# A change to a kernel

A Trainium2 kernel in Tile. Each change is traced through the code before it is run; then its result is given, and at the end why.

## The inputs

From the reference program:

~~~python
D_MODEL = 2048
BATCH = 1
SEQ = 256
DEPTH = 1
CTX_LEN = 256
GRID_W = 64
HEAD_DIM = 64
N_Q_HEADS = D_MODEL // (2 * HEAD_DIM)
N_KV_HEADS = N_Q_HEADS // 4
ATTN_WIDTH = N_Q_HEADS * HEAD_DIM
KV_WIDTH = N_KV_HEADS * HEAD_DIM
POOL_WINDOWS = (2, 4, 8, 16)
POOL_GROUPS = len(POOL_WINDOWS)
POOL_WIDTH = D_MODEL - ATTN_WIDTH
POOL_GROUP_DIM = POOL_WIDTH // POOL_GROUPS
MIX_WIDTH = ATTN_WIDTH + POOL_WIDTH
IN_WIDTH = ATTN_WIDTH + 2 * KV_WIDTH + POOL_WIDTH
D_FF = 4 * D_MODEL
WINDOW = 128
BLOCK = 128
ROPE_BASE = 10000.0
N_MOD = 6
EPS = 1e-6
NEG_INF = -1e30
HEAD_DIM_2 = 128
N_HEADS = 4
BRANCH_WIDTH = N_HEADS * HEAD_DIM_2
N_BRANCHES = 4
DIFF_DIM = HEAD_DIM_2 // 2
IDX_HEADS = 16
IDX_DIM = 64
TOPK_MAX = 256
DILATED_CONFIGS = ((128, 1), (512, 4), (2048, 16))
N_BUCKETS = 32
MAX_DISTANCE = 2048
BLOCK_Q = 128
RMS_EPS = 1e-6
N_BIAS_HEADS = 3 * N_HEADS
QKV_COLS = 3 * BRANCH_WIDTH
IN_OFFSETS = tuple(int(o) for o in np.cumsum(IN_SIZES)[:-1])
def setup_inputs(seed=0):
    out = dict(first_inputs(seed))
    for name, value in second_inputs(seed + 1).items():
        if name != "x":
            out[name + "_2"] = value
    return out
def setup_inputs(seed=0):
    import zlib
    import numpy as np
    out = dict(_drawn_inputs(seed))
    spreads = {}
    factors = {'ctx': 2.785,
     'norm_attn_w': 8.0,
     'norm_mlp_w': 4.705,
     'attn_sink': 8.0,
     'diff_lq1_2': 200.0,
     'diff_lk1_2': 6.645,
     'diff_lq2_2': 45.368,
     'diff_lk2_2': 14.811,
     'diff_subln_w_2': 4.587}
    for name, (base, spread) in spreads.items():
        noise = np.random.default_rng([zlib.crc32(name.encode()), seed]).standard_normal(out[name].shape)
        drawn = base * np.exp(spread * noise) if base else spread * noise
        out[name] = jnp.asarray(drawn.astype(out[name].dtype))
    for name, factor in factors.items():
        out[name] = (out[name] * factor).astype(out[name].dtype)
    return out
~~~

## The kernel

This version passes the check below. Parts that the changes do not touch are left out, as marked.

~~~python
from collections import deque
from contextlib import ExitStack
import concourse.bass as bass
import concourse.tile as tile
from concourse import mybir
from concourse._compat import with_exitstack
FP32 = mybir.dt.float32
F32R = mybir.dt.float32r
AF = mybir.ActivationFunctionType
OP = mybir.AluOpType
AX = mybir.AxisListType
PSUM = bass.MemoryType.PSUM
DRAM = bass.MemoryType.DRAM
D = 2048
T = 256
EPS = 1e-6
NEG = -1e30
LOWEST = -3e38
TAKEN = -3.4e38
RAW, RAW_EXTRA = 3, 2
CTX_AT = "u0"
FILL, ADA_IN, ADA_POOL, ADA_REST = 4, 10, 4, 1
KINDS3 = ("n", "v") * 7 + ("n", "n")
LP1, LAG, LAGK = 1.2, 3, 2
RATES = (1.2, 1.2, 1.2, 1.0)
C1_COS, C1_SIN, C1_SEL, C1_N = 0, 128, 256, 258
C2_TRI, C2_CNT, C2_CAUSAL, C2_SCORE, C2_N = 0, 256, 512, 768, 1024
Z0, GATE0, DSA0, IDXQ0, IDXK0, FOX0, FOXF0, DIFF0, DIL0 = 0, 2048, 10240, 11776, 12800, 12880, 14416, 14420, 15956
@with_exitstack
def two_blocks_kernel(ctx: ExitStack, tc: tile.TileContext, I, out: bass.AP):
    nc = tc.nc
    ctx.enter_context(tc.manual_schedule())
    V, S, G, PE = nc.vector, nc.scalar, nc.gpsimd, nc.tensor
    const = ctx.enter_context(tc.tile_pool(name="const", bufs=1))
    raw_p = ctx.enter_context(tc.tile_pool(name="raw", bufs=RAW))
    w_p = ctx.enter_context(tc.tile_pool(name="w", bufs=5))
    xr = ctx.enter_context(tc.tile_pool(name="xr", bufs=8))
    nat = ctx.enter_context(tc.tile_pool(name="nat", bufs=1))
    dram = ctx.enter_context(tc.tile_pool(name="scratch", bufs=1, space=DRAM))
    ps_p = ctx.enter_context(tc.tile_pool(name="ps", bufs=1, space=PSUM))
    banks = {"acc": 4, "ada": 1, "b": 3}
    def bank(shape, name="bk", tag="b"):
        return ps_p.tile(shape, FP32, tag=tag, name=name, bufs=banks[tag])
    def xtile(tag, dt=F32R, shape=(128, 4, 256)):
        return xr.tile(list(shape), dt, tag=tag, name="x" + tag)
    def act(out_, in_, func=AF.Copy, **kw):
        S.activation(out=out_, in_=in_, func=func, **kw)
    def sub_lo(lo, full, hi):
        V.tensor_tensor(out=lo, in0=full, in1=hi.bitcast(FP32), op=OP.subtract)
    def bc(ap, shape):
        return ap.to_broadcast(shape)
    hp, lp, cq = deque(), deque(), deque()
    ctx_on = [False]
    def step(q):
        while q:
            try:
                next(q[0])
                return True
            except StopIteration:
                q.popleft()
        return False
    lp_rate, due = [1.0], [0.0]
    def beside(w):
        due[0] += w
        while due[0] >= 1:
            due[0] -= 1
            step(lp)
    def tick():
        if not step(hp) and ctx_on[0]:
            step(cq)
        beside(lp_rate[0])
    def drain(q):
        while step(q):
            pass
    items, raws, units = [], {}, []
    state = dict(issued=0, up=0, uw=0, hold=None)
    AHEAD = 3
    extra = dict(pool=None, until=0, raw=0, part=0, main=0, sums=(0, 0))
    from_extra, with_issue = {}, {}
    w_units, wtiles = [], {}
    accs = {}
    after_item, g_part = {}, {}
    def add_w(name, parts, kt, n):
        i = len(items)
        items.append(("w", parts, kt, n))
        for h in range(2):
            units.append((i, h))
            w_units.append((i, h))
        return i
    def add_direct(kind, key, k, src):
        i = len(items)
        items.append((kind, key, k, src))
        units.append((i, 0))
        return i
    def issue():
        i = state["issued"]
        if i >= len(items):
            return
        home = None
        if i < extra["until"]:
            home = "raw" if not extra["raw"] else "part" if not extra["part"] and not (
                extra["sums"][0] <= i <= extra["sums"][1]) else None
        if home:
            extra[home] += 1
            from_extra[i] = home
            r = extra["pool"].tile([128, 2048], FP32, tag=home, name="raw", bufs=1)
        elif extra["main"] < RAW:
            extra["main"] += 1
            r = raw_p.tile([128, 2048], FP32, tag="raw", name="raw")
        else:
            return
        state["issued"] += 1
        it = items[i]
        if i in with_issue:
            with_issue.pop(i)()
        if it[0] == "w":
            _, parts, kt, n = it
            v = r[:, 0:kt * n].rearrange("p (k n) -> p k n", k=kt)
            for src, c0, c1 in parts:
                nc.sync.dma_start(v[:, :, c0:c1], src.rearrange("(k p) n -> p k n", p=128))
            raws[i] = v
        elif it[0] == "ak":
            raws[i] = r[:, 0:4 * it[3].shape[1]].rearrange("p (k n) -> p k n", k=4)
            nc.sync.dma_start(raws[i], it[3].rearrange("(k p) n -> p k n", p=128))
        else:
            raws[i] = r.rearrange("p (k n) -> p k n", k=4)
            nc.sync.dma_start(r, it[3])
    def prep():
        if state["up"] >= len(units):
            return
        i, h = units[state["up"]]
        state["up"] += 1
        it = items[i]
        while i not in raws:
            issue()
        r = raws[i]
        if it[0] == "w":
            _, parts, kt, n = it
            kh = kt // 2
            wh = w_p.tile([128, kh, n], F32R, tag="wh", name="wh")
            wl = w_p.tile([128, kh, n], F32R, tag="wl", name="wl")
            src = r[:, h * kh:(h + 1) * kh, :]
            act(wh, src)
            sub_lo(wl, src, wh)
            wtiles[i, h] = (wh, wl)
            state["uw"] += 1
            done = h == 1
        elif it[0] == "av":
            _, key, k, _ = it
            rf = r.rearrange("p k n -> p (k n)")
            c = cst[:, k, 0:1]
            new = key not in g_part
            if new:
                g_part[key] = extra["pool"].tile([128, 2048], FP32, tag="part", name="g_part", bufs=1)
            gp = g_part[key]
            for h_ in range(2):
                s_ = slice(1024 * h_, 1024 * h_ + 1024)
                if new:
                    V.tensor_scalar(gp[:, s_], rf[:, s_], c, None, op0=OP.mult)
                else:
                    V.scalar_tensor_tensor(out=gp[:, s_], in0=rf[:, s_], scalar=c, in1=gp[:, s_], op0=OP.mult, op1=OP.add)
            done = True
        else:
            kind, key, k, _ = it
            n_k = 4 if kind == "ak" else FILL if key == ("g", 5) else 16
            n = r.shape[2]
            if k == 0:
                accs[key] = bank([128, n], "adab", "ada")
            for j in range(4):
                PE.matmul(out=accs[key][32 * j:32 * j + 32, :], lhsT=cst[:, 4 * k + j if kind == "ak" else k, :],
                          rhs=r[:, j, :], start=k == 0, stop=k == n_k - 1 and key not in g_part)
            if k == n_k - 1:
                if key in g_part:
                    gp = g_part.pop(key)
                    for j in range(4):
                        PE.matmul(out=accs[key][32 * j:32 * j + 32, :], lhsT=ones[:, 0:32], rhs=gp[:, 512 * j:512 * j + 512],
                                  start=False, stop=True)
                rows = b1.tile([128, 512], FP32, tag="rows", name="rows", bufs=1)[:, 0:n]
                act(rows, accs.pop(key))
                after_item[key[0]](rows, *key[1:])
            done = True
        if done:
            raws.pop(i)
            extra[from_extra.get(i, "main")] -= 1
            issue()
    w_used = [0]
    def next_kind():
        return items[units[state["up"]][0]][0] if state["up"] < len(units) else None
    def ahead(n=AHEAD):
        while n and state["uw"] < min(w_used[0] + AHEAD, len(w_units)) and not (
                state["hold"] is not None and state["up"] >= state["hold"] and next_kind() != "w"):
            prep()
            n -= 1
    def take(i, h, n=AHEAD):
        w_used[0] += 1
        while (i, h) not in wtiles:
            prep()
        ahead(n)
        return wtiles.pop((i, h))
    def mm3(acc, xs, wh, wl, first, last):
        hi, lo = xs
        PE.matmul(out=acc, lhsT=hi, rhs=wh, start=first, stop=False)
        PE.matmul(out=acc, lhsT=hi, rhs=wl, start=False, stop=False)
        PE.matmul(out=acc, lhsT=lo, rhs=wh, start=False, stop=last)
    def use_item(i, k0, klast, pairs, ticks=True):
        kt = items[i][2]
        kh = kt // 2
        for h in range(2):
            wh, wl = take(i, h)
            for j in range(kh):
                k = k0 + h * kh + j
                for acc, lhs in pairs:
                    mm3(acc, lhs(k), wh[:, j], wl[:, j], k == 0, k == klast)
            if ticks:
                tick()
    def new_acc(n=512):
        return bank([128, n], "acc", "acc")
    def block(idx, lhs, n=512):
        a = [new_acc(n) for _ in range(2)]
        pairs = [(a[t], (lambda k, t=t: lhs(k, t))) for t in range(2)]
        k = 0
        total = sum(items[i][2] for i in idx)
        for i in idx:
            use_item(i, k, total - 1, pairs)
            k += items[i][2]
        return a
    def pair(order, lhs, before=None):
        acc = [[new_acc() for _ in range(2)] for _ in range(2)]
        n = max(g for _, g, _ in order)
        for e, g, i in order:
            if before:
                before(g)
            use_item(i, 4 * g, 4 * n + 3, [(acc[e][t], (lambda k, t=t: lhs(k, t))) for t in range(2)])
        return acc
    def lhs_of(hi, lo):
        def f(k, t):
            s = slice(t * 128, (t + 1) * 128)
            return hi[k // 4][:, k % 4, s], lo[k // 4][:, k % 4, s]
        return f
    def w_block(w, r0, c0, kts=16, n=512):
        return [add_w("w", [(w[r0 + 512 * g:r0 + 512 * (g + 1), c0:c0 + n], 0, n)], 4, n) for g in range(kts // 4)]
    w_ada, w_in, w_out = I["w_ada"][0], I["w_in"][0], I["w_out"][0]
    w_up, w_down = I["w_mlp_up"][0], I["w_mlp_down"][0]
    w_in2, w_out2 = I["w_in_2"][0], I["w_out_2"][0]
    w_br = I["w_branch_2"][0]
    COLS = {"q0": 0, "q1": 512, "kv": 1024, "u0": 1536, "u1": 2048}
    win_blk = {}
    GROUPS = ((0, 2), (2, 2), (4, 4), (8, 4), (12, 4))
    LAST = len(GROUPS) - 1
    def ada_k(chunk, g, k):
        k0, n = GROUPS[g]
        c = chunk * D + k0 * 128
        add_direct("ak", ("col", chunk, g), k, w_ada[512 * k:512 * (k + 1), c:c + n * 128])
    ada_q, KINDS = deque(), []
    for key, chunk in (("g", 2), ("mod", 4), ("mod", 3)):
        for k in range(16):
            ada_q.append(((key, chunk), k, w_ada[128 * k:128 * (k + 1), chunk * D:(chunk + 1) * D]))
            KINDS.append("a" + KINDS3[k])
    def ada_n(n):
        for _ in range(n):
            if ada_q:
                add_direct(KINDS.pop(0) if KINDS else "an", *ada_q.popleft())
    for k in range(4):
        ada_k(0, 0, k)
    for k in range(4):
        ada_k(1, 0, k)
    IN_ORDER = (("q0", "q1", "u0", "u1", "kv"),) * LAST + (("kv", "u0", "u1", "q0", "q1"),)
    for g, (k0, n) in enumerate(GROUPS):
        nxt = [(c, g + 1, k) for c in range(2) for k in range(4)] if g < LAST else []
        for nm in IN_ORDER[g]:
            win_blk[nm, g] = add_w("w", [(w_in[128 * k0:128 * (k0 + n), COLS[nm]:COLS[nm] + 512], 0, 512)], n, 512)
            for _ in range(2):
                if nxt:
                    ada_k(*nxt.pop(0))
                elif g == LAST and len(ada_q) > 48 - ADA_IN:
                    ada_n(1)
    wo_blk = {}
    def add_wo(n, g):
        wo_blk[n, g] = add_w("w", [(w_out[512 * g:512 * (g + 1), 512 * n:512 * n + 512], 0, 512)], 4, 512)
    for n in range(4):
        for g in (2, 3):
            add_wo(n, g)
            ada_n(ADA_POOL)
    for n in (0, 2):
        for g in (0, 1):
            for e in (0, 1):
                add_wo(n + e, g)
                ada_n(ADA_REST)
    assert not ada_q
    up_blk, down_blk, fill_unit = {}, {}, []
    for k in range(16):
        ada_q.append((("g", 5), k, w_ada[128 * k:128 * (k + 1), 5 * D:6 * D]))
    sums = [i for i, it in enumerate(items) if it[0] == "av"]
    extra["sums"] = (sums[0], sums[-1] + 12)
    KINDS.extend(["an"] * FILL + ["av"] * (16 - FILL))
    def wtile(w, r, c):
        return add_w("w", [(w[r:r + 512, c:c + 512], 0, 512)], 4, 512)
    LATE = tuple((e, g) for gs in ((0, 1, 2), (3,)) for e in (0, 1) for g in gs)
    BOTH = tuple((e, g) for g in range(4) for e in (0, 1))
    count = [0]
    for c in range(4):
        for n in range(4):
            up_blk[c, n] = []
            for e, g in BOTH if c + n == 0 else [] if c == 0 and n == 1 else [(0, g) for g in range(4)]:
                up_blk[c, n].append((e, g, wtile(w_up, 512 * g, c * 2048 + (n + e) * 512)))
                if c:
                    count[0] += 1
                    ada_n(count[0] % 2)
                elif n + g + e == 0:
                    fill_unit.append(len(units))
                    ada_n(FILL)
        for n in range(4):
            down_blk[c, n] = [wtile(w_down, c * 2048 + 512 * g, n * 512) for g in range(4)]
    assert not ada_q
    def pair_w(w, r0, c0, c1, order):
        return [(e, g, wtile(w, r0 + 512 * g, (c0, c1)[e])) for e, g in order]
    in2 = {}
    for nm, c0, nb in (("dsa", DSA0, 3), ("sm", 0, 0), ("idx", IDXQ0, 2), ("fox", FOX0, 3), ("diff", DIFF0, 3),
                       ("dil", DIL0, 3), ("z", Z0, 4)):
        if nm == "sm":
            in2["sm"] = [add_w("w", [(w_in2[:, IDXK0:IDXK0 + 80], 0, 80), (w_in2[:, FOXF0:FOXF0 + 4], 80, 84)], 16, 84)]
        else:
            if nm == "dsa":
                in2["dsa", 0] = pair_w(w_in2, 0, c0, c0 + 512, LATE)
            for j in range(2 if nm == "dsa" else 0, nb):
                in2[nm, j] = w_block(w_in2, 0, c0 + 512 * j)
    br_blk = {}
    for n in range(4):
        for b in range(4):
            in2["gate", b, n] = w_block(w_in2, 0, GATE0 + b * D + n * 512)
            br_blk[b, n] = [add_w("w", [(w_br[b, :, n * 512:(n + 1) * 512], 0, 512)], 4, 512)]
    wo2_blk = [pair_w(w_out2, 0, 0, 512, LATE), *(w_block(w_out2, 0, 512 * n) for n in (2, 3))]
    ident = const.tile([128, 128], FP32, name="ident")
    nc.sync.dma_start(ident, I["ident"])
    b1_stack = ctx.enter_context(ExitStack())
    b1 = b1_stack.enter_context(tc.tile_pool(name="b1", bufs=2, reuse_waits="tile"))
    def rows_of(dst, r0, nm, n):
        a = I[nm]
        S.dma_start(dst[r0:r0 + n, :], bass.AP(tensor=a.tensor, offset=a.offset, ap=[[128, n], [1, 128]]))
    crows = b1.tile([32, 128], FP32, name="crows", bufs=1)
    rows_of(crows, 0, "c", 16)
    rows_of(crows, 16, "c_ctx", 16)
    extra.update(pool=b1, until=up_blk[1, 0][0][2])
    for _ in range(2):
        issue()
    xn = nat.tile([128, 2, D], FP32, tag="n1", name="xn")
    cn = nat.tile([128, 2, D], FP32, tag="n2", name="cn")
    def load_x(t):
        def f():
            nc.sync.dma_start(xn[:, t], I["x"][0, t * 128:(t + 1) * 128, :])
        return f
    def load_ctx(t):
        def f():
            nc.sync.dma_start(cn[:, t], I["ctx"][0, t * 128:(t + 1) * 128, :])
        return f
    c1 = b1.tile([128, C1_N], FP32, name="c1", bufs=1)
    vrows = b1.tile([72, 128], FP32, name="vrows", bufs=1)
    brows = b1.tile([96, 128], FP32, name="brows", bufs=1)
    rows_of(brows, 0, "b_ada", 96)
    S.dma_start(c1, I["c1"])
    for r0, nm, n in ((0, "norm_attn_w", 16), (16, "norm_mlp_w", 16), (32, "final_norm_w", 16), (48, "norm_w_2", 16),
                      (64, "pool_scale", 8)):
        rows_of(vrows, r0, nm, n)
    with_issue[2] = load_x(0)
    with_issue[3] = load_x(1)
    with_issue[win_blk["q1", 0]] = load_ctx(0)
    with_issue[win_blk["u0", 0]] = load_ctx(1)
    for _ in range(RAW + RAW_EXTRA - 2):
        issue()
    sink = b1.tile([128, 8, 2, 2], FP32, name="sink", bufs=1)
    a = I["attn_sink"]
    sink1 = b1.tile([128, 16], FP32, name="sink1", bufs=1)
    G.dma_start(sink1, bass.AP(tensor=a.tensor, offset=a.offset, ap=[[0, 128], [1, 16]]))
    gb = {}
    def gate_bias(chunk):
        gb[chunk] = b1.tile([128, 512], FP32, tag="gb", name="gb", bufs=1)
        G.memset(gb[chunk], 0.0)
        a = I["b_ada"]
        for n in range(4):
            G.dma_start(gb[chunk][32 * n:32 * n + 1, :], bass.AP(tensor=a.tensor, offset=a.offset + chunk * D + n * 512,
                                                                 ap=[[512, 1], [1, 512]]))
    ones = const.tile([128, 128], FP32, name="ones")
    G.memset(ones, 1.0)
    half_neg = const.tile([128, 8], FP32, name="half_neg")
    G.memset(half_neg, -0.5)
    warm = b1.tile([128, 1], FP32, name="warm", bufs=1)
    act(warm, half_neg[:, 0:1], AF.Sigmoid)
    bk = bank([128, 32])
    PE.transpose(bk, crows, ident[0:32, 0:32])
    sg = b1.tile([128, 32], FP32, name="sg", bufs=1)
    act(sg, bk, AF.Sigmoid)
    cst = b1.tile([128, 16, 32], FP32, name="cst", bufs=1)
    G.memset(cst, 0.0)
    V.tensor_tensor(out=cst[:, :, 0:2].rearrange("p k c -> p c k"), in0=bk.rearrange("p (c k) -> p c k", c=2),
                    in1=sg.rearrange("p (c k) -> p c k", c=2), op=OP.mult)
    vt = const.tile([128, 72], FP32, name="vt")
    bt = const.tile([128, 96], FP32, name="bt")
    naw, nmw, fnw, nw2, psc = (vt[:, a:b] for a, b in ((0, 16), (16, 32), (32, 48), (48, 64), (64, 72)))
    fnw2c = const.tile([128, 16], FP32, name="fnw2c")
    def vectors():
        bk = bank([128, 4, 128])
        PE.transpose(bk[:, 0, 0:72], vrows, ident[0:72, 0:72])
        PE.transpose(bk[:, 1, 0:96], brows, ident[0:96, 0:96])
        V.tensor_copy(out=vt, in_=bk[:, 0, 0:72])
        V.tensor_copy(out=bt, in_=bk[:, 1, 0:96])
        V.tensor_tensor(out=fnw2c, in0=fnw, in1=nw2, op=OP.mult)
    gate_bias(2)
    identr = b1.tile([128, 128], F32R, name="identr", bufs=1)
    V.tensor_copy(out=identr, in_=ident)
    maskr = b1.tile([128, 2, 128], F32R, name="maskr", bufs=1)
    mask = b1.tile([128, 2, 128], FP32, tag="p", name="mask", bufs=3)
    G.dma_start(mask, I["mask"])
    V.tensor_copy(out=maskr, in_=mask)
    sink8 = b1.tile([128, 8, 2, 2], FP32, name="sink8", bufs=1)
    V.tensor_copy(out=sink, in_=bc(sink1.rearrange("p (a e) -> p a e", e=2)[:, :, None, :], [128, 8, 2, 2]))
    V.tensor_scalar(sink8, sink, 8.0, None, op0=OP.mult)
    def rstd_of(ss, n, name, width=D):
        r = const.tile([128, n], FP32, tag="rstd", name=name, bufs=6)
        V.tensor_scalar(r, ss, 1.0 / width, EPS, op0=OP.mult, op1=OP.add)
        G.tensor_tensor(out=r, in0=r, in1=half_neg[:, 0:n], op=OP.pow)
        return r
    def squares(x2d, ss_col, pool, j=None):
        if j is None:
            j = pool.tile([128, 512], FP32, tag="rm", name="junk")
        act(j, x2d, AF.Square, accum_out=ss_col)
    ss0 = const.tile([128, 4, 4], FP32, name="ss0")
    sum0 = const.tile([128, 4], FP32, name="sum0")
    def first_norm(src, t, i):
        for q in range(4):
            squares(src[:, t, q * 512:(q + 1) * 512], ss0[:, i, q:q + 1], b1)
        V.tensor_reduce(out=sum0[:, i:i + 1], in_=ss0[:, i], axis=AX.X, op=OP.add)
        r = rstd_of(sum0[:, i:i + 1], 1, "rs0")
        V.tensor_scalar(src[:, t], src[:, t], r, None, op0=OP.mult)
    for t in range(2):
        first_norm(xn, t, t)
    def ctx_norm():
        for t in range(2):
            first_norm(cn, t, 2 + t)
            yield
    sh_col = const.tile([128, 16, 2], FP32, name="sh_col")
    sc_col = const.tile([128, 16, 2], FP32, name="sc_col")
    shm_col = const.tile([128, 16], FP32, name="shm_col")
    scm_col = const.tile([128, 16], FP32, name="scm_col")
    hx, hc = [], []
    def scaled(src, hi, lo, sc):
        act(hi, src, scale=sc)
        V.scalar_tensor_tensor(out=lo, in0=src, scalar=sc, in1=hi.bitcast(FP32), op0=OP.mult, op1=OP.subtract)
    def affine(src, hi, lo, pr, k0, sc, sh):
        v = b1.tile([128, 2, 256], FP32, tag="v", name="v")
        for j in range(2):
            k = k0 + 2 * pr + j
            act(v[:, j], src[:, j], AF.Identity, scale=sc[:, k:k + 1], bias=sh[:, k:k + 1])
        act(hi[:, 2 * pr:2 * pr + 2], v)
        sub_lo(lo[:, 2 * pr:2 * pr + 2], v, hi[:, 2 * pr:2 * pr + 2])
    cq.append(ctx_norm())
    def first_cols(rows, chunk, g):
        if chunk == 0:
            colbs[g] = bank([128, 2, 4, 2], "colb")
        hp.append(first_cols_post(rows, chunk, g, colbs[g]))
        if chunk == 1:
            hp.append(h_group(g, 0))
            cq.append(h_group(g, 1))
    def first_cols_post(rows, chunk, g, colb):
        k0, n = GROUPS[g]
        for m in range(n):
            PE.matmul(out=colb[:, chunk, m, :], lhsT=rows[:, m * 128:(m + 1) * 128], rhs=c1[:, C1_SEL:C1_SEL + 2],
                      start=True, stop=True)
        s = slice(k0, k0 + n)
        b = bc(bt[:, 16 * chunk + k0:16 * chunk + k0 + n, None], [128, n, 2])
        if chunk == 0:
            V.tensor_tensor(out=sh_col[:, s], in0=colb[:, 0, 0:n], in1=b, op=OP.add)
        else:
# ... lines 473 to 475 left out
        yield
    def mod_cols(rows, chunk):
        bk = bank([128, 4, 4], "colr")
        for m in range(4):
            PE.matmul(out=bk[:, m, :], lhsT=rows[:, m * 128:(m + 1) * 128], rhs=ident[:, 0:128:32], start=True, stop=True)
        dst = shm_col if chunk == 3 else scm_col
        V.tensor_tensor(out=dst.rearrange("p (j m) -> p m j", j=4), in0=bk,
                        in1=bt[:, 16 * chunk:16 * chunk + 16].rearrange("p (j m) -> p m j", j=4), op=OP.add)
        if chunk == 4:
            V.scalar_tensor_tensor(out=dst, in0=dst, scalar=1.0, in1=nmw, op0=OP.add, op1=OP.mult)
        yield
    g_rows, colbs = {}, {}
    after_item["col"] = first_cols
    after_item["mod"] = lambda rows, chunk: hp.append(mod_cols(rows, chunk))
    def g_done(rows, chunk):
        g_rows[chunk] = rows
        if chunk == 2:
            V.tensor_tensor(out=gb[2], in0=rows, in1=gb[2], op=OP.add)
            g_rows[2] = gb[2]
# ... lines 495 to 509 left out
    def emit_until(i):
        while units[state["up"]][0] < i:
            prep()
    def in_block(nm, g, more=False):
# ... lines 514 to 517 left out
        for h in range(2):
            wh, wl = take(i, h)
            for iw, w in enumerate(who):
                while len(w) < k0 + n:
                    assert step((hp, cq)[iw])
                if h == 0:
                    a += [new_acc() for _ in range(2)]
# ... lines 525 to 547 left out
    while len(hx) < 2:
        step(hp)
    for g in range(LAST):
        for nm in IN_ORDER[g]:
# ... lines 552 to 556 left out
    def rope(ps, nh, t, tag):
        m = b1.tile([128, 512], FP32, tag="rm", name="rm")[:, 0:nh * 64]
# ... lines 559 to 567 left out
        for a in range(nh // 4):
            r = b1.tile([128, 4, 2, 64], FP32, tag=tag, name="dup", bufs=3 if tag == "p" else 2)
# ... lines 570 to 573 left out
    x1 = nat.tile([128, 2, D], FP32, tag="n1", name="x1")
    for t in range(2):
        G.dma_start(x1[:, t], I["x"][0, t * 128:(t + 1) * 128, :])
    KH, KL = [], []
    QS = []
    def dup_t(dst, src):
        PE.transpose(dst, src.rearrange("p b d -> p (b d)"), ident)
    def k_post(j):
# ... lines 582 to 584 left out
        else:
            kr = b1.tile([128, 4, 2, 64], FP32, tag="p", name="dup", bufs=3)
# ... lines 587 to 617 left out
    def pool(a):
# ... lines 619 to 625 left out
        for g in range(2):
# ... lines 627 to 631 left out
            pt = b1.tile([128, 2, 256], FP32, tag="p", name="pt", bufs=3)
# ... lines 633 to 640 left out
                              rhs=pts[g][:, c, :], start=c == 0, stop=c == 1)
            for d in range(2):
                k = 2 * g + d
                scaled(bk[:, d], mx_hi[2 + a][:, k], mx_lo[2 + a][:, k], psc[:, 4 * a + k:4 * a + k + 1])
            if a + g == 2:
                done["pool"] = 1
            yield
    in_block("kv", LAST)
    for _ in range(2):
        KH.append(xtile("R", shape=(128, 2, 512)))
        KL.append(xtile("R", shape=(128, 2, 512)))
    for j in (2, 0, 3, 1):
        hp.append(k_post(j))
    vn = [proj[nm][:, t, 256:512] for nm in ("kv", "kvc") for t in range(2)]
    for a in range(2):
        in_block(f"u{a}", LAST, True)
        hp.append(pool(a))
    in_block("q0", LAST, True)
    QS.append(nat.tile([128, 16, 256], F32R, tag="n2", name="QS"))
    for t in range(2):
        hp.append(q_post(0, t))
    in_block("q1", LAST, True)
    while "pool" not in done:
        step(hp)
    lp.extend(hp)
    hp.clear()
    for t in range(2):
        lp.append(q_post(1, t))
    negm = b1.tile([128, 32], FP32, name="negm", bufs=1)
    psum_ = b1.tile([128, 32], FP32, name="psum_", bufs=1)
    esk = b1.tile([128, 32], FP32, name="esk", bufs=1)
    rcp = b1.tile([128, 32], FP32, name="rcp", bufs=1)
    sinkf, sink8f = (e.rearrange("p a t e -> p (a t e)") for e in (sink, sink8))
    def attn1():
        sb, pb, ob, fin = {}, {}, {}, []
        for u in range(32 + 5):
            if u < 32:
                h, t = 2 * (u // 4) + u % 2, u // 2 % 2
                g = h // 4
                s = bank([128, 512], "s", "acc")
                q = QS[0][:, h, t * 128:(t + 1) * 128]
                PE.matmul(out=s, lhsT=q, rhs=KH[g // 2][:, g % 2, :], start=True, stop=False)
                m = 1 - t
                PE.matmul(out=s[:, m * 128:(m + 1) * 128], lhsT=identr, rhs=maskr[:, t], start=False, stop=False)
                PE.matmul(out=s, lhsT=q, rhs=KL[g // 2][:, g % 2, :], start=False, stop=True)
                mx = b1.tile([128, 1], FP32, tag="mx", name="mx")
                V.tensor_reduce(out=mx, in_=s, axis=AX.X, op=OP.max)
                V.tensor_scalar(negm[:, u:u + 1], mx, sink8f[:, u:u + 1], -0.125, op0=OP.max, op1=OP.mult)
                p = b1.tile([128, 512], FP32, tag="p", name="p", bufs=3)
                act(p, s, AF.Exp, scale=0.125, bias=negm[:, u:u + 1], accum_out=psum_[:, u:u + 1])
                sb[u] = p
                done["scores"] = u == 31
                yield
            w = u - 3
            if 0 <= w < 32 and w % 2 == 1:
                pair_, t = w // 4, w // 2 % 2
                g = pair_ // 2
                if t == 0:
                    ob[pair_] = bank([128, 2, 2, 128], "o")
                for j in range(4):
                    for e in range(2):
                        PE.matmul(out=ob[pair_][64 * e:64 * e + 64, 0, t, :], lhsT=vn[j][:, g * 64:(g + 1) * 64],
                                  rhs=pb[w - 1 + e][:, j, :], start=j == 0, stop=j == 3)
                del pb[w - 1], pb[w]
                if t == 1:
                    c = slice(w - 3, w + 1)
                    V.tensor_tensor(out=esk[:, c], in0=sinkf[:, c], in1=negm[:, c], op=OP.add)
                    act(esk[:, c], esk[:, c], AF.Exp)
                    V.tensor_tensor(out=rcp[:, c], in0=esk[:, c], in1=psum_[:, c], op=OP.add)
                    V.reciprocal(out=rcp[:, c], in_=rcp[:, c])
                    rw = b1.tile([128, 2, 2, 64], FP32, tag="v", name="rw")
                    V.tensor_copy(out=rw, in_=bc(rcp[:, c].rearrange("p (t e) -> p t e", t=2)[:, :, :, None], [128, 2, 2, 64]))
                    o = b1.tile([128, 2, 128], FP32, tag="v", name="o")
                    act(o, ob[pair_][:, 0])
                    fin.append((pair_, rw, o, u))
                yield
            if 0 <= u - 2 < 32:
                p = sb.pop(u - 2)
                bk = bank([128, 4, 128])
                for j in range(4):
                    PE.transpose(bk[:, j, :], p[:, j * 128:(j + 1) * 128], ident)
                pt = b1.tile([128, 4, 128], FP32, tag="pt", name="pt")
                act(pt, bk)
                pb[u - 2] = pt
                yield
            if fin and fin[0][3] < u:
                pair_, rw, o, _ = fin.pop()
                bk = ob.pop(pair_)
                for t in range(2):
                    PE.transpose(bk[:, 1, t, :], rw[:, t].rearrange("p e d -> p (e d)"), ident)
                V.tensor_tensor(out=o, in0=o, in1=bk[:, 1], op=OP.mult)
                if pair_ % 4 == 0:
                    mx_hi[pair_ // 4], mx_lo[pair_ // 4] = xtile("X"), xtile("X")
                hi, lo = (e[pair_ // 4][:, pair_ % 4] for e in (mx_hi, mx_lo))
                o = o.rearrange("p t n -> p (t n)")
                act(hi, o)
                sub_lo(lo, o, hi)
                yield
    def g_row(chunk, n):
        bk = bank([128, 512], "grow")
        PE.matmul(out=bk, lhsT=bc(ident[:, 32 * n:32 * n + 1], [128, 128]), rhs=g_rows[chunk], start=True, stop=chunk == 2)
        if chunk == 5:
            PE.matmul(out=bk, lhsT=ones, rhs=g_part["g", 5][:, n * 512:(n + 1) * 512], start=False, stop=True)
        g = b1.tile([128, 512], FP32, tag="rm", name="g")
        act(g, bk)
        return g
    fm = lhs_of(mx_hi, mx_lo)
    ss1 = const.tile([128, 2, 4], FP32, name="ss1")
    def add_gated(a, n, square):
        g = g_row(2, n)
        for t in range(2):
            o = b1.tile([128, 512], FP32, tag="rm", name="o")
            xs = x1[:, t, n * 512:(n + 1) * 512]
            V.tensor_tensor(out=o, in0=a[t], in1=g, op=OP.mult)
            V.tensor_tensor(out=xs, in0=xs, in1=o, op=OP.add)
            if square:
                squares(xs, ss1[:, t, n:n + 1], b1)
    def ada_next():
        kind = next_kind()
        if kind in ("an", "av"):
            prep()
            if kind == "an":
                beside(LP1 * 1.4)
            return True
    lp.append(attn1())
    state["hold"] = 0
    for n in range(4):
        a = [new_acc() for _ in range(2)]
        for g in (2, 3):
            i = wo_blk[n, g]
            for h in range(2):
                wh, wl = take(i, h, 0)
                for j in range(2):
                    k = 4 * g + 2 * h + j
                    ahead(1)
                    for t in range(2):
                        mm3(a[t], fm(k, t), wh[:, j], wl[:, j], k == 8, k == 15)
                        beside(LP1)
                    ada_next()
            while ada_next():
                pass
            ahead()
        add_gated(a, n, False)
        del a
    while not done["scores"]:
        step(lp)
    state["hold"] = fill_unit[0]
    xTs = []
    def x1_t(n):
        xt = xtile("R", FP32)
        xTs.append(xt)
        yield
        for pr in range(2):
            bk = bank([128, 2, 256])
            for j in range(2):
                for t in range(2):
                    c = n * 512 + (2 * pr + j) * 128
                    PE.transpose(bk[:, j, t * 128:(t + 1) * 128], x1[:, t, c:c + 128], ident)
            for j in range(2):
                k = 4 * n + 2 * pr + j
                act(xt[:, 2 * pr + j], bk[:, j], scale=scm_col[:, k:k + 1])
            yield
    for n in (0, 2):
        acc = [[new_acc() for _ in range(2)] for _ in range(2)]
        for g in (0, 1):
            if g:
                drain(lp)
            for e in range(2):
                use_item(wo_blk[n + e, g], 4 * g, 7, [(acc[e][t], (lambda k, t=t: fm(k, t))) for t in range(2)])
                if g:
                    add_gated(acc[e], n + e, True)
                    hp.append(x1_t(n + e))
    sum1 = const.tile([128, 2], FP32, name="sum1")
    V.tensor_reduce(out=sum1, in_=ss1, axis=AX.X, op=OP.add)
    rs1 = rstd_of(sum1, 2, "rs1")
    while next_kind() in ("an", "av"):
        prep()
    state["hold"] = None
    drain(hp)
    gate_bias(5)
    hm_hi, hm_lo = [], []
    rsb = bank([128, 256], "rsb")
    for t in range(2):
        dg = b1.tile([128, 128], FP32, tag="v", name="dg")
        V.tensor_scalar(dg, ident, rs1[:, t:t + 1], None, op0=OP.mult)
        PE.matmul(out=rsb[:, t * 128:(t + 1) * 128], lhsT=ones, rhs=dg, start=True, stop=True)
    def hm_group(n):
        hi, lo = xtile("X"), xtile("X")
        for pr in range(2):
            y = xTs[n][:, 2 * pr:2 * pr + 2]
            V.tensor_tensor(out=y, in0=y, in1=bc(rsb[:, None, :], [128, 2, 256]), op=OP.mult)
            for j in range(2):
                k = 4 * n + 2 * pr + j
                h = hi[:, 2 * pr + j]
                act(h, y[:, j], AF.Identity, bias=shm_col[:, k:k + 1])
                V.scalar_tensor_tensor(out=lo[:, 2 * pr + j], in0=y[:, j], scalar=shm_col[:, k:k + 1],
                                       in1=h.bitcast(FP32), op0=OP.add, op1=OP.subtract)
            if pr:
                hm_hi.append(hi)
                hm_lo.append(lo)
            yield
            if n > 1:
                yield
    def have_hm(g):
        while len(hm_hi) <= g:
            assert step(hp)
    for n in range(4):
        hp.append(hm_group(n))
    macc = nat.tile([128, 2, D], FP32, tag="n2", name="macc")
    ss2 = const.tile([128, 2, 4], FP32, name="ss2")
    x2_hi, x2_lo = [], []
    def up_post(rs, hi, lo):
        for pr in range(2):
            bk = bank([128, 2, 256])
            for j in range(2):
                for t in range(2):
                    PE.transpose(bk[:, j, t * 128:(t + 1) * 128], rs[t][:, (2 * pr + j) * 128:(2 * pr + j + 1) * 128], ident)
            v = b1.tile([128, 2, 256], FP32, tag="v", name="v")
            act(v, bk, AF.Square)
            V.tensor_copy(out=hi[:, 2 * pr:2 * pr + 2], in_=v)
            sub_lo(lo[:, 2 * pr:2 * pr + 2], v, hi[:, 2 * pr:2 * pr + 2])
            yield
    def x2_group(n):
        hi, lo = xtile("X"), xtile("X")
        yield
        for pr in range(2):
            bk = bank([128, 2, 256])
            for j in range(2):
                k = 4 * n + 2 * pr + j
                for t in range(2):
                    PE.transpose(bk[:, j, t * 128:(t + 1) * 128], x1[:, t, k * 128:(k + 1) * 128], ident)
            for j in range(2):
                scaled(bk[:, j], hi[:, 2 * pr + j], lo[:, 2 * pr + j], fnw2c[:, 4 * n + 2 * pr + j:4 * n + 2 * pr + j + 1])
            if pr:
                x2_hi.append(hi)
                x2_lo.append(lo)
            yield
    fh = lhs_of(hm_hi, hm_lo)
    for c in range(4):
        if c == 1:
            V.tensor_tensor(out=gb[5], in0=g_rows[5], in1=gb[5], op=OP.add)
            g_rows[5] = gb[5]
        h_hi, h_lo = [], []
        for n in range(4):
# ... lines 885 to 888 left out
            for t in range(2):
                r = b1.tile([128, 512], FP32, tag="p", name="r", bufs=3)
# ... lines 891 to 916 left out
    r12 = const.tile([128, 2], FP32, name="r12")
# ... lines 918 to 920 left out
    b2 = b2_stack.enter_context(tc.tile_pool(name="b2", bufs=2, reuse_waits="tile"))
    def wt(shape, name="w"):
        return b2.tile(list(shape), FP32, tag="w", name=name, bufs=6)
    def row_piece(r, vec, q):
        G.dma_start(r, bass.AP(tensor=vec.tensor, offset=vec.offset + q * 512, ap=[[0, 128], [1, 512]]))
        return r
    sum2 = const.tile([128, 2], FP32, name="sum2")
# ... lines 928 to 946 left out
    c2 = b2.tile([128, C2_N], FP32, name="c2", bufs=1)
# ... lines 948 to 950 left out
    relb = b2.tile([32, 12], FP32, name="relb", bufs=1)
    G.dma_start(relb, I["rel_bias_2"])
    hv = b2.tile([128, 2, 512], FP32, tag="T", name="hv")
# ... lines 954 to 956 left out
    sw8 = b2.tile([128, 128], FP32, name="sw8", bufs=1)
    a = I["diff_subln_w_2"]
    G.dma_start(sw8, bass.AP(tensor=a.tensor, offset=a.offset, ap=[[0, 128], [1, 128]]))
    lqk = b2.tile([128, 4, 64], FP32, name="lqk", bufs=1)
# ... lines 961 to 963 left out
    fb = b2.tile([128, 4], FP32, name="fb", bufs=1)
    a = I["fox_b_f_2"]
    G.dma_start(fb, bass.AP(tensor=a.tensor, offset=a.offset, ap=[[0, 128], [1, 4]]))
    dist_bias = dram.tile([12, 128, 383], FP32, name="dist_bias")
    lam = b2.tile([128, 4], FP32, name="lam", bufs=1)
    def tables():
# ... lines 970 to 976 left out
        for i in range(2):
            pr = b2.tile([128, 64], FP32, tag="lp", name="lp", bufs=1)
# ... lines 979 to 985 left out
    def bias_tile(h0):
        t = b2.tile([128, 4, 256], FP32, tag="T", name="T")
        G.dma_start(t, bass.AP(tensor=dist_bias.tensor, offset=dist_bias.offset + h0 * 128 * 383 + 127,
                               ap=[[382, 128], [128 * 383, 4], [1, 256]]))
        return t
    f2 = lhs_of(x2_hi, x2_lo)
    QT, KT, VN, done = {}, {}, {}, {}
    def ensure(*names):
        for nm in names:
            while nm not in done:
                assert step(lp), nm
    def qk_post(nats, dst):
        yield
# ... lines 999 to 1009 left out
    def proj_t(idx, a=None, names=()):
        a = a or block(idx, f2)
        ensure(*names)
        drain_r12()
        nats = []
        for t in range(2):
            n_ = b2.tile([128, 512], FP32, tag="n", name="n", bufs=4)
            act(n_, a[t], scale=r12[:, t:t + 1])
            nats.append(n_)
        dst = xtile("R", FP32)
        hp.append(qk_post(nats, dst))
        return dst
    ready = []
    def drain_r12():
        if not ready:
            drain(hp)
            ready.append(1)
    def proj_v(idx, *names):
        a = block(idx, f2)
        ensure(*names)
        dst = xtile("R", FP32, (128, 2, 512))
        for t in range(2):
            act(dst[:, t], a[t], scale=r12[:, t:t + 1])
        return dst
    def have_x2(g):
        while len(x2_hi) <= g:
            assert step(hp)
    def qkv(nm, names=((), ())):
        a = pair(in2[nm, 0], f2, have_x2) if nm == "dsa" else (None, None)
        QT[nm] = proj_t(in2[nm, 0], a[0], names[0])
        KT[nm] = proj_t(in2.get((nm, 1)), a[1], names[0])
        VN[nm] = proj_v(in2[nm, 2], *names[1])
    onat = None
    UNITS = ((0, (0, 1, 2, 3), 128), (1, (0, 1), 256), (1, (2, 3), 256))
    def raw_scores(nm, u, part=None):
        t, hs, nk = UNITS[u]
        p = slice(0, 128) if part is None else slice(64 * part, 64 * part + 64)
        s = bank([128, len(hs), nk], "s")
        for i, h in enumerate(hs):
            PE.matmul(out=s[:, i, :], lhsT=QT[nm][p, h, t * 128:(t + 1) * 128], rhs=KT[nm][p, h, 0:nk],
                      start=True, stop=True)
        return s
    def biased(s, u, scale, bias):
        t, hs, nk = UNITS[u]
        L = wt([128, len(hs), nk], "L")
        b = bias[t] if isinstance(bias, tuple) else bias
        b = b[:, hs[0]:hs[-1] + 1, b.shape[2] - nk:]
        V.scalar_tensor_tensor(out=L, in0=s, scalar=scale, in1=b, op0=OP.mult, op1=OP.add)
        return L
    def tops(L, nh):
        st = b2.tile([128, 3, 4], FP32, tag="st", name="st", bufs=8)
        V.tensor_reduce(out=st[:, 0, 0:nh], in_=L, axis=AX.X, op=OP.max)
        V.tensor_scalar(st[:, 1, 0:nh], st[:, 0, 0:nh], -1.0, None, op0=OP.mult)
        return L, st
    def exps(u, x):
        L, st = x
        for i in range(len(UNITS[u][1])):
            act(L[:, i], L[:, i], AF.Exp, bias=st[:, 1, i:i + 1], accum_out=st[:, 2, i:i + 1])
        return x
    def turn(e, u):
        t, hs, nk = UNITS[u]
        bk = bank([128, 4, 128])
        ef = e.rearrange("p h k -> p (h k)")
        for j in range(4):
            PE.transpose(bk[:, j, :], ef[:, j * 128:(j + 1) * 128], ident)
        pt = b2.tile([128, 4, 128], FP32, tag="pt", name="pt")
        if u % 2:
            V.tensor_copy(out=pt, in_=bk)
        else:
            act(pt, bk)
        return pt
    def times_v(nm, pt, u):
        t, hs, nk = UNITS[u]
        nj = nk // 128
        o = bank([128, len(hs), 128], "o")
        for i, h in enumerate(hs):
            for j in range(nj):
                PE.matmul(out=o[:, i, :], lhsT=pt[:, i * nj + j, :], rhs=VN[nm][:, j, h * 128:(h + 1) * 128],
                          start=j == 0, stop=j == nj - 1)
        return o
    def out_view(b, u):
        t, hs, nk = UNITS[u]
        return onat[:, b, t, hs[0] * 128:(hs[-1] + 1) * 128].rearrange("p (h d) -> p h d", h=len(hs))
    def pipelined(stages, n=3):
        live = {}
        for i in range(n + len(stages) - 1):
            for k, f in enumerate(stages):
                if 0 <= i - k < n:
                    live[i - k] = f(i - k, live.get(i - k))
                    yield
    def store(b):
        def f(u, x):
            nm, pt, r = x
            nh = len(UNITS[u][1])
            o = times_v(nm, pt, u)
            V.tensor_tensor(out=out_view(b, u), in0=o, in1=bc(r[:, 0:nh, None], [128, nh, 128]), op=OP.mult)
        return f
    def turned(nm):
        def f(u, x):
            e, st = x
            nh = len(UNITS[u][1])
            V.reciprocal(out=st[:, 0, 0:nh], in_=st[:, 2, 0:nh])
            return nm, turn(e, u), st[:, 0]
        return f
    SC = 128.0 ** -0.5
    def dsa(qi, ki, w4):
# ... lines 1116 to 1118 left out
        for t in range(2):
            nk = 128 * (t + 1)
            sc = b2.tile([128, 256], FP32, tag="sc", name="sc")
# ... lines 1122 to 1139 left out
            for rnd in range(8):
                m8 = b2.tile([128, 8], FP32, tag="m8", name="m8")
# ... lines 1142 to 1149 left out
        def first(u, _):
            t, hs, nk = UNITS[u]
            L = biased(raw_scores("dsa", u), u, SC, bias)
            V.tensor_tensor(out=L, in0=L, in1=bc(keep[t][:, None, 0:nk], [128, len(hs), nk]), op=OP.add)
            return tops(L, len(hs))
        yield from pipelined((first, exps, turned("dsa"), store(0)))
        done["dsa"] = 1
    def fox(f_nat):
        drain(hp)
        f = b2.tile([128, 5, 8], FP32, name="f", bufs=1)
# ... lines 1160 to 1181 left out
        cq = b2.tile([128, 2, 4], FP32, name="cq", bufs=1)
# ... lines 1183 to 1187 left out
        a0 = b2.tile([128, 4, 128], FP32, name="a0", bufs=1)
        a1 = b2.tile([128, 4, 256], FP32, tag="T", name="a1")
# ... lines 1190 to 1203 left out
        def first(u, _):
            return tops(biased(raw_scores("fox", u), u, SC, (a0, a1)), len(UNITS[u][1]))
        yield from pipelined((first, exps, turned("fox"), store(1)))
        done["fox"] = 1
    def diff():
        drain(hp)
        bias = bias_tile(4)
        def part(i):
            return lambda u: tops(biased(raw_scores("diff", u, i), u, 0.125, bias), len(UNITS[u][1]))
        def first(u, _):
            return part(0)(u)
        def second(u, x):
            exps(u, x)
            return x, part(1)(u)
        def third(u, x):
            exps(u, x[1])
            return x
        def fourth(u, x):
            nh = len(UNITS[u][1])
            (L0, s0), (L1, s1) = x
            V.reciprocal(out=s0[:, 0, 0:nh], in_=s0[:, 2, 0:nh])
            V.reciprocal(out=s1[:, 0, 0:nh], in_=s1[:, 2, 0:nh])
            V.tensor_scalar(s1[:, 0, 0:nh], s1[:, 0, 0:nh], lam[:, 3:4], None, op0=OP.mult)
            for i in range(nh):
                V.tensor_scalar(L1[:, i], L1[:, i], s1[:, 0, i:i + 1], None, op0=OP.mult)
                V.scalar_tensor_tensor(out=L0[:, i], in0=L0[:, i], scalar=s0[:, 0, i:i + 1], in1=L1[:, i],
                                       op0=OP.mult, op1=OP.subtract)
            return L0
        def fifth(u, e):
            return turn(e, u)
        def sixth(u, pt):
            nh = len(UNITS[u][1])
            ps = times_v("diff", pt, u)
            st = b2.tile([128, 3, 4], FP32, tag="st", name="st", bufs=8)
            j = wt([128, 512], "junk")
            for i in range(nh):
                act(j[:, 0:128], ps[:, i], AF.Square, scale=2.0 ** -70, accum_out=st[:, 1, i:i + 1])
            return ps, st
        def seventh(u, x):
            nh = len(UNITS[u][1])
            ps, st = x
            V.tensor_scalar(st[:, 2, 0:nh], st[:, 1, 0:nh], 2.0 ** -12, None, op0=OP.is_lt)
            o = wt([128, nh, 128], "o")
            V.tensor_tensor(out=o, in0=ps, in1=bc(st[:, 2, 0:nh, None], [128, nh, 128]), op=OP.mult)
            return o, st
        def eighth(u, x):
            nh = len(UNITS[u][1])
            o, st = x
            j = wt([128, 512], "junk")
            for i in range(nh):
                act(j[:, 0:128], o[:, i], AF.Square, accum_out=st[:, 0, i:i + 1])
            return x
        def last(u, x):
            nh = len(UNITS[u][1])
            o, st = x
            rs = rstd_of(st[:, 0, 0:nh], nh, "rsd", 128)
            ov = out_view(2, u)
            for i in range(nh):
                V.scalar_tensor_tensor(out=ov[:, i], in0=o[:, i], scalar=rs[:, i:i + 1], in1=sw8, op0=OP.mult, op1=OP.mult)
# ... lines 1263 to 1267 left out
        def first(u, _):
            return tops(biased(raw_scores("dil", u), u, SC, bias), len(UNITS[u][1]))
        def third(u, x):
            t, hs, nk = UNITS[u]
            nh = len(hs)
            L, st = x
            V.tensor_tensor(out=L, in0=L, in1=bc(c2[:, None, C2_CNT + 256 - nk:C2_CNT + 256], [128, nh, nk]), op=OP.mult)
            V.tensor_reduce(out=st[:, 2, 0:nh], in_=L, axis=AX.X, op=OP.add)
            return x
# ... lines 1277 to 1279 left out
    sm = b2.tile([128, 2, 4], FP32, name="sm", bufs=1)
    w4 = b2.tile([128, 2, 16], FP32, name="w4", bufs=1)
    ki = b2.tile([128, 256], FP32, name="ki", bufs=1)
# ... lines 1283 to 1313 left out
    onat = nat.tile([128, 4, 2, 512], FP32, tag="n2", name="onat")
# ... lines 1315 to 1326 left out
    def split_t(src_of, hi, lo, pr):
        bk = bank([128, 2, 256])
        for j in range(2):
            for t in range(2):
                PE.transpose(bk[:, j, t * 128:(t + 1) * 128], src_of(2 * pr + j, t), ident)
        act(hi[:, 2 * pr:2 * pr + 2], bk)
        sub_lo(lo[:, 2 * pr:2 * pr + 2], bk, hi[:, 2 * pr:2 * pr + 2])
    def t_post(src, hi, lo):
        yield
        for pr in range(2):
            split_t(lambda k, t: src[t][:, k * 128:(k + 1) * 128], hi, lo, pr)
            yield
    for b, nm in enumerate(("dsa", "fox", "diff", "dil")):
# ... lines 1340 to 1342 left out
        for t in range(2):
            sg_ = wt([128, 512], "sg")
            act(sg_, a[t], AF.Sigmoid, scale=r12[:, t:t + 1])
            y = b2.tile([128, 512], FP32, tag="n", name="y", bufs=4)
# ... lines 1347 to 1354 left out
    merged = nat.tile([128, 2, D], FP32, tag="n2", name="merged")
# ... lines 1356 to 1360 left out
    b3 = ctx.enter_context(tc.tile_pool(name="b3", bufs=2, reuse_waits="tile"))
    fy = [lhs_of([y_hi[b]], [y_lo[b]]) for b in range(4)]
    m_hi, m_lo = [], []
    for n in range(4):
        for b in range(4):
            gs = [merged[:, t, 0:512] for t in range(2)] if n + b == 0 else []
            a = block(in2["gate", b, n], f2) if n + b else ()
            for t in range(len(a)):
                g = b3.tile([128, 512], FP32, tag="g", name="g", bufs=4)
# ... lines 1370 to 1379 left out
        if n < 3:
            hi, lo = (b3.tile([128, 4, 256], F32R, tag="M", name="M", bufs=6) for _ in range(2))
# ... lines 1382 to 1387 left out
    for q in range(4):
        w_row.append(row_piece(b3.tile([128, 512], FP32, tag="row", name="row", bufs=4), I["final_norm_w_2"], q))
    fo = lhs_of(m_hi, m_lo)
    def finish(a, n, t):
        xs = x2[:, t, n * 512:(n + 1) * 512]
        V.tensor_tensor(out=xs, in0=a[t], in1=xs, op=OP.add)
        squares(xs, ss2[:, t, n:n + 1], b3)
        if n < 3:
            V.tensor_tensor(out=xs, in0=xs, in1=w_row[n], op=OP.mult)
    def leave(t):
        V.tensor_reduce(out=sum2[:, t:t + 1], in_=ss2[:, t], axis=AX.X, op=OP.add)
        r = rstd_of(sum2[:, t:t + 1], 1, "rs4")
        xs = x2[:, t, 3 * 512:]
        V.tensor_tensor(out=xs, in0=xs, in1=w_row[3], op=OP.mult)
        for q in range(4):
            s = slice(q * 512, (q + 1) * 512)
            if q % 2:
                act(x2[:, t, s], x2[:, t, s], scale=r)
            else:
                V.tensor_scalar(x2[:, t, s], x2[:, t, s], r, None, op0=OP.mult)
            nc.sync.dma_start(out[0, t * 128:(t + 1) * 128, s], x2[:, t, s])
# ... lines 1409 to 1426 left out
_INS = ["x", "c", "ctx", "c_ctx", "norm_attn_w", "norm_mlp_w", "w_ada", "b_ada", "w_in", "attn_sink", "pool_w",
# ... lines 1428 to 1430 left out
_OUTS = [((1, 256, 2048), "float32")]
# ... lines 1432 to 1471 left out
def kernel(**inputs):
# ... lines 1473 to 1479 left out
    for name, a in [(n, inputs[n]) for n in _INS] + list(_constants().items()):
        a = _np.ascontiguousarray(a)
        arrays[f"in_{name}_dram"] = a
        args[name] = nc.dram_tensor(f"in_{name}_dram", a.shape, _mybir.dt.from_np(a.dtype), kind="ExternalInput").ap()
    outs = []
    for i, (shape, dtype) in enumerate(_OUTS):
        dt = _mybir.dt.from_np(_np.dtype(dtype))
        outs.append(nc.dram_tensor(f"out_{i}_dram", shape, dt, kind="ExternalOutput").ap())
# ... lines 1488 to 1493 left out
~~~

## The check

Each version is built for the chip and then run in the instruction-level simulator with its race detector on. The run must end, and the outputs must be finite and agree with the reference within bounds. A version can fail by a data race, a semaphore race, a deadlock, NaN or inf, wrong values, a read of memory that it has not written, or a refusal by the build. The simulator fills memory that was never written with NaN and refuses most reads of bytes that still belong to an earlier tile. Tile gives a tile its slot at its first write; tiles of one tag take their slots in the order in which the code first writes them, while other ready work may be reordered; a deadlock over slots is found when the kernel is built.

## Change 1, to the kernel above

~~~diff
--- before.py
+++ after.py
@@ -19,8 +19,9 @@
 TAKEN = -3.4e38
 RAW, RAW_EXTRA = 3, 2
 CTX_AT = "u0"
-FILL, ADA_IN, ADA_POOL, ADA_REST = 4, 10, 4, 1
+FILL, ADA_IN = 4, 10
 KINDS3 = ("n", "v") * 7 + ("n", "n")
+ADA_POOL = (5, 5, 5, 5, 5, 5, 4, 4)
 LP1, LAG, LAGK = 1.2, 3, 2
 RATES = (1.2, 1.2, 1.2, 1.0)
 C1_COS, C1_SIN, C1_SEL, C1_N = 0, 128, 256, 258
@@ -255,7 +256,7 @@
     for key, chunk in (("g", 2), ("mod", 4), ("mod", 3)):
         for k in range(16):
             ada_q.append(((key, chunk), k, w_ada[128 * k:128 * (k + 1), chunk * D:(chunk + 1) * D]))
-            KINDS.append("a" + KINDS3[k])
+            KINDS.append("an" if chunk == 2 else "a" + KINDS3[k])
     def ada_n(n):
         for _ in range(n):
             if ada_q:
@@ -280,12 +281,11 @@
     for n in range(4):
         for g in (2, 3):
             add_wo(n, g)
-            ada_n(ADA_POOL)
+            ada_n(ADA_POOL[2 * n + g - 2])
     for n in (0, 2):
         for g in (0, 1):
             for e in (0, 1):
                 add_wo(n + e, g)
-                ada_n(ADA_REST)
     assert not ada_q
     up_blk, down_blk, fill_unit = {}, {}, []
     for k in range(16):
@@ -758,6 +758,7 @@
     def ada_next():
         kind = next_kind()
         if kind in ("an", "av"):
+            step(hp)
             prep()
             if kind == "an":
                 beside(LP1 * 1.4)
~~~

### Trace

1. The diff in order.
   - Constants: `ADA_REST` goes; `ADA_POOL` becomes an 8-tuple, 38 in total.
   - `KINDS`: chunk 2 becomes all `"an"` (bank `ada`, tag `rows`; no `part` sum). The mod chunks keep `KINDS3`.
   - Pool loop: `ada_n(ADA_POOL[2 * n + g - 2])`.
   - Rest loop: no `ada_n`.
   - `ada_next`: `step(hp)` before `prep()`, which can run `mod_cols` (tag `b`, reads `rows`).

2. Is the queue emptied? 48 entries enter. At LAST, five names times two trips pass `len(ada_q) > 38`, taking 10. The tuple index runs 0 (n=0,g=2) to 7 (n=3,g=3): six fives and two fours make 38. 48-10-38 = 0, so `assert not ada_q` holds. `KINDS` pops in step, so the later `FILL` kinds still pair with ("g", 5).

3. Does chunk 2 sum correctly without `av`? k=0 allocates `accs`; each k issues four matmuls into quadrants 32j with `start=k == 0`. At k=15, `key not in g_part` gives stop. The Trainium skill's PSUM page clears written bits per bank and quadrant, so the four starts do not disturb each other. Row 32j holds the c product, and `g_row` selects row 32n through `ident`. The value is the same sum.

4. Is `g_rows[2]` ready for the first `add_gated`? ("g",2) ends at ada index 15. The two inner `while ada_next()` loops of n=0 bring the count to at least 20, and `g_done` adds into `gb[2]` at once. Ready.

5. The `part` slot (one buffer). `sums[0]` moves to mod 4's k=1, ada index 17, so earlier items may be staged in `part`. Could one still be live when `g_part` is first written? `prep` takes units in order; every earlier item has been read and `extra[...] -= 1` done before item `sums[0]`, whose own index is barred from `part`. At the far end the last `av` is L = mod 3 k=13, k=15 is L+2, and `part` reopens at L+13. At most five raws are outstanding, so L+13 is issued after L+7 or so. mod 4's sum is popped at k=15 before mod 3's k=1. No overlap.

6. `rows` has `bufs=1`, and `mod_cols` reads it later from `hp`. Previously mod 3 ended in the rest loop, where `tick` had already stepped `hp`. Now index 47 falls in the pool loop, which never ticks. Would `rows` for mod 3 be requested before `mod_cols(…, 4)` has read its own? mod 4 finishes at index 31; the next `ada_next` runs `step(hp)`, and one step performs all of `mod_cols` up to its `yield`. `hold` = 0 keeps `ahead` off ada items, so the 16 items from 32 to 47 pass mainly through `ada_next`. The added line closes it.

7. mod 3's own `mod_cols` is appended at index 47; the next `ada_next` sees kind "w" and does not step. The first `use_item` tick of the rest loop runs it, before any `x1_t` is queued there. The next `rows`, ("g",5) k=3, is prepped after those ticks, since `hold` is `fill_unit[0]`. `scm_col` is written before `x1_t` reads it, and `shm_col` before `hm_group`.

8. What else can `step(hp)` run? `lp.extend(hp); hp.clear()` precedes the loop, so only `mod_cols` is there. It is called from the main flow, not inside a generator. Its `b` bank of three stands beside attn1's one long-lived `o`; the transposes and `g_row` are read in the same stretch that writes them. attn1 already writes four transpose tiles during one `o` lifetime, so a free slot is taken rather than a fixed rotation. One remains.

9. Loop by hand. First, wo(0,2): the four `ada_next` calls of the steps take up to four items, the inner `while` takes the rest up to the next "w", and `ahead` prepares the weights that follow. A middle trip, n=1: five items. Last, n=3,g=3: none is left to take, and `ahead` moves on in the rest weights. `uw` stays within `w_used`+3, under five slots. Some items may be prepped earlier by in_block (left out); `take` preps whatever is missing.

10. Extra `an` items advance attn1 further: 24 at most against about 18, at 1.68 steps each. If attn1 ends early, `step` returns False. X tiles then are mx groups 0, 1 and 3, hi and lo, six of eight. `done["scores"]` stays True. The `v` pair `rw`/`o` held across a yield meets no `v` request from `mod_cols`.

11. Weighing: counts, sums and slots agree. The riskiest access is the second mod `rows` write into the single slot, closed by `step(hp)` in `ada_next`. in_block and q_post are left out, but no printed line leads to a fault. The forecast is a pass.

Verdict before the run: it passes the check (chance of passing: 89 in 100).

### Result

The version passed the check. It also gave the right result on a Trainium2 chip.

## Why change 1 passed

A near version deadlocked:

~~~text
DeadlockException: Deadlock detected!
Tile rows_3104 (needed by I-3105, InstActivation from kernel.py::48) is waiting for a slot of tag 'rows' (without tag= or offset=, a tile's tag is its name) of pool 'b1' (bufs=1); all of that tag's slots are held by rows_2464.
Tile raw_3132 (needed by I-3133, InstDMACopy from kernel.py::121) is waiting for a slot of tag 'raw' (without tag= or offset=, a tile's tag is its name) of pool 'b1' (bufs=1); all of that tag's slots are held by raw_2979.
If the tiles on a line above must be live at the same time, raise bufs= for their tag or give some of them another tag.
  line 1488, in kernel: with _tile.TileContext(nc) as tc:
~~~

From that version to this one:

~~~diff
--- before.py
+++ after.py
@@ -759,4 +759,5 @@
         kind = next_kind()
         if kind in ("an", "av"):
+            step(hp)
             prep()
             if kind == "an":
~~~

The fragile place is the single `rows` slot (`bufs=1`). When mod 4 reaches k=15, `act(rows, accs.pop(key))` fills it, but its reader `mod_cols` is only appended to `hp`. The new counts put mod 3's k=15 in the pool loop as well. That loop calls `beside` and `ahead`, which step `lp` or run `prep`, never `hp`. The added `step(hp)` runs all of `mod_cols` up to its `yield` at the next ada item (index 32), 15 items before the one (index 47) at which mod 3 asks for `rows`. Its matmuls, the last readers, are therefore emitted first.

The near version lacks only that line. Its message says that `rows_3104`, needed by the activation I-3105, waits for `rows_2464`. Likely these are mod 3's and mod 4's tiles, since the ("g", 2) tile is read at once in `g_done`. The second line, `raw_3132` behind `raw_2979`, is likely a consequence.

The rule comes from the code and the message: with one slot, and every engine's order fixed by `tc.manual_schedule()`, the old tile's reader must not be emitted behind work that waits for the next tile's first write. In the passing kernel before the change, mod 3 ended in the rest loop, where `use_item` calls `tick`, which steps `hp`. Tile refused the near version while building, so nothing of it reached a chip.

The trace in hindsight. Step 6 decided it: it names the one-buffer `rows` tag, sees that the pool loop never ticks `hp`, and closes the risk with the added line. The near version's message confirms that hazard. The recounts agree: 10 + 38 = 48 ada items, mod 4 ending at ada index 31 and mod 3 at 47, and 24 `an` items in the pool loop against 18 before.

Step 9 leaned on the left-out `in_block` for items prepared early, and step 8 on a free slot being taken for the `b` banks. The pass shows that neither broke this version. Step 10's count of X tiles does not show the earlier ones, allocated in left-out lines; the build's success settles that slots sufficed.

To carry over. When work is moved into a loop that does not step a deferred queue, check that the reader of each one-buffer tile waiting in that queue is emitted before the next tile of that tag is first written.
